# A change to a kernel

A Trainium2 kernel in Tile. Each change is traced through the code before it is run; then its result is given, and at the end why.

## The inputs

From the reference program:

~~~python
D_MODEL = 1024
BATCH = 1
SEQ = 512
DEPTH = 2
CHUNK = 64
QBLOCK = 128
N_A = DEPTH // 2
N_B = DEPTH - N_A
FOX_HEADS = 16
FOX_HEAD_DIM = 64
FOX_WIDTH = FOX_HEADS * FOX_HEAD_DIM
MLA_HEADS = 16
MLA_NOPE = 128
MLA_ROPE = 64
MLA_V = 128
KV_LORA = 256
Q_LORA = 768
ROPE_THETA = 10000.0
D_FF = 2816
CONV_W = 3
EPS = 1e-6
kernel_name = 'hybrid_fox_mla_yoco_convffn'
_drawn_inputs = setup_inputs
def setup_inputs(seed: int = 0) -> dict:
    key = jax.random.key(seed)
    ks = jax.random.split(key, 24)
    f32 = jnp.float32
    res = (2.0 * DEPTH) ** -0.5
    def nrm(k, shape, scale):
        return jax.random.normal(k, shape, f32) * scale
    def gain(k, shape):
        return 1.0 + 0.02 * jax.random.normal(k, shape, f32)
    w_fox_in = jnp.concatenate([
        nrm(ks[2], (N_A, D_MODEL, 3 * FOX_WIDTH), D_MODEL ** -0.5),
        nrm(ks[3], (N_A, D_MODEL, FOX_HEADS), 0.1 * D_MODEL ** -0.5)], axis=-1)
    return {
        'x': jax.random.normal(ks[0], (BATCH, SEQ, D_MODEL), f32),
        'fox_norm': gain(ks[1], (N_A, D_MODEL)),
        'w_fox_in': w_fox_in,
        'b_fox_f': jax.random.uniform(ks[4], (N_A, FOX_HEADS), f32, 1.0, 6.0),
        'w_fox_out': nrm(ks[5], (N_A, FOX_WIDTH, D_MODEL), FOX_WIDTH ** -0.5 * res),
        'kv_in_norm': gain(ks[6], (D_MODEL,)),
        'w_dkv': nrm(ks[7], (D_MODEL, KV_LORA + MLA_ROPE), D_MODEL ** -0.5),
        'kv_norm': gain(ks[8], (KV_LORA,)),
        'w_uk': nrm(ks[9], (KV_LORA, MLA_HEADS * MLA_NOPE), KV_LORA ** -0.5),
        'w_uv': nrm(ks[10], (KV_LORA, MLA_HEADS * MLA_V), KV_LORA ** -0.5),
        'mla_norm': gain(ks[11], (N_B, D_MODEL)),
        'w_dq': nrm(ks[12], (N_B, D_MODEL, Q_LORA), D_MODEL ** -0.5),
        'q_norm': gain(ks[13], (N_B, Q_LORA)),
        'w_uq': nrm(ks[14], (N_B, Q_LORA, MLA_HEADS * (MLA_NOPE + MLA_ROPE)), Q_LORA ** -0.5),
        'w_mla_out': nrm(ks[15], (N_B, MLA_HEADS * MLA_V, D_MODEL), (MLA_HEADS * MLA_V) ** -0.5 * res),
        'ffn_norm': gain(ks[16], (DEPTH, D_MODEL)),
        'w_ffn_in': nrm(ks[17], (DEPTH, D_MODEL, 2 * D_FF), D_MODEL ** -0.5),
        'ffn_conv_w': nrm(ks[18], (DEPTH, CONV_W, 2 * D_FF), CONV_W ** -0.5),
        'ffn_conv_b': nrm(ks[19], (DEPTH, 2 * D_FF), 0.01),
        'w_ffn_out': nrm(ks[20], (DEPTH, D_FF, D_MODEL), D_FF ** -0.5 * res),
        'final_norm': gain(ks[21], (D_MODEL,)),
    }
def setup_inputs(seed=0):
    import zlib
    import numpy as np
    out = dict(_drawn_inputs(seed))
    spreads = {}
    factors = {'fox_norm': 8.0,
     'kv_in_norm': 8.0,
     'kv_norm': 8.0,
     'mla_norm': 8.0,
     'q_norm': 8.0,
     'ffn_norm': 4.981,
     'ffn_conv_b': 8.0,
     'final_norm': 2.744}
    for name, (base, spread) in spreads.items():
        noise = np.random.default_rng([zlib.crc32(name.encode()), seed]).standard_normal(out[name].shape)
        drawn = base * np.exp(spread * noise) if base else spread * noise
        out[name] = __import__('jax').numpy.asarray(drawn.astype(out[name].dtype))
    for name, factor in factors.items():
        out[name] = (out[name] * factor).astype(out[name].dtype)
    return out
~~~

## The kernel

This version passes the check below.

~~~python
from contextlib import ExitStack
import concourse.bass as bass
import concourse.tile as tile
from concourse import mybir
from concourse._compat import with_exitstack
F32 = mybir.dt.float32
F32R = mybir.dt.float32r
AF = mybir.ActivationFunctionType
ALU = mybir.AluOpType
AX = mybir.AxisListType
PSUM = bass.MemoryType.PSUM
DRAM = bass.MemoryType.DRAM
P = 128
S = 512
NT = S // P
D = 1024
KD = D // P
DEPTH = 2
FH, FD = 16, 64
MH, MN, MR, MV = 16, 128, 64, 128
KVL, QL = 256, 768
KQ = QL // P
KL = KVL // P
DFF = 2816
KF = DFF // P
EPS = 1e-6
NEG = -1e38
BIG = 3e38
FSCALE = FD ** -0.5
MSCALE = (MN + MR) ** -0.5
G_FOX, G_FFN, G_KVIN, G_MLA, G_KV, G_Q, G_FIN, G_N = 0, 8, 24, 32, 40, 42, 48, 56
C_ID, C_MF, C_MM, C_COS, C_SIN, C_U, C_N = 0, 128, 640, 1152, 1664, 2176, 2688
R2 = 4
VCH = (0, 384, 768, 1040)
FOX_FILL = {12: (4, (0,) * 4), 13: ((0, 0, 1, 1), (1,) * 4), 14: ((0, 1, 2, 2), (2,) * 4), 15: ((2,), (3,) * 7)}
MLA_FILL = {13: ((), ((0, 6),)), 14: (((0, 6),), ((0, 2), (1, 1))), 15: (((0, 1), (1, 2)), ((1, 5),))}
FIN_POOL = (6, 7)
@with_exitstack
def tile_kernel(ctx, tc, xT_d, gains_d, bf_d, const_d, conv_d, wv_d, wq_d, wk_d, wfo_d,
                wdq_d, wdkv_d, wuqn_d, wuqr_d, wuk_d, wuv_d, wmo_d, wfi_d, wfu_d, out_d):
    nc = tc.nc
    v, a, g, pe = nc.vector, nc.scalar, nc.gpsimd, nc.tensor
    sp = ctx.enter_context(tc.tile_pool(name="sp", bufs=1))
    cp = ctx.enter_context(tc.tile_pool(name="cp", bufs=1))
    wp = ctx.enter_context(tc.tile_pool(name="wp", bufs=2))
    bp = ctx.enter_context(tc.tile_pool(name="bp", bufs=3))
    ps = ctx.enter_context(tc.tile_pool(name="ps", bufs=3, space=PSUM))
    dp = ctx.enter_context(tc.tile_pool(name="dp", bufs=1, space=DRAM))
    cnt = [0]
    def T(pool, shape, dt, tag, bufs=None):
        cnt[0] += 1
        kw = {} if bufs is None else {"bufs": bufs}
        return pool.tile(shape, dt, tag=tag, name=f"{tag}_{cnt[0]}", **kw)
    def acc():
        return T(ps, [P, 512], F32, "acc", 3)
    def att():
        return T(ps, [P, 512], F32, "att", 5)
    def r2():
        return T(cp, [P, 512], F32, "r2", R2)
    def big(k, name):
        return T(bp, [P, 8, 2, S], F32R, "big", 3)[:, :k]
    def f(ap):
        return ap.bitcast(F32)
    def mm3(out, w, x, start, stop):
        (wh, wl), (xh, xl) = w, x
        pe.matmul(out, wh, xh, start=start, stop=False)
        pe.matmul(out, wh, xl, start=False, stop=False)
        pe.matmul(out, wl, xh, start=False, stop=stop)
    def load_w(src, shape, gain=None, eng=None, into=None, pieces=1):
        n = 1
        for s in shape[1:]:
            n *= s
        raw = T(wp, [P, 1024], F32, "raw", 3)[:, :n]
        cuts = [slice(i * n // pieces, (i + 1) * n // pieces) for i in range(pieces)]
        for c in cuts:
            nc.sync.dma_start(raw[:, c], src[:, c])
        if gain is not None:
            k, c = gain
            r3 = raw.rearrange("p (k c) -> p k c", c=n // k)
            g.tensor_tensor(out=r3, in0=r3, in1=c.unsqueeze(2).to_broadcast([P, k, n // k]), op=ALU.mult)
        if into is None:
            into = T(wp, [P, 1024], F32R, "whi", 2), T(wp, [P, 1024], F32R, "wlo", 2)
        hi, lo = (t[:, :n] for t in into)
        for c in cuts:
            a.copy(hi[:, c], raw[:, c])
            (eng or v).tensor_tensor(out=lo[:, c], in0=raw[:, c], in1=f(hi[:, c]), op=ALU.subtract)
        names = " ".join(f"d{i}" for i in range(len(shape) - 1))
        kw = {f"d{i}": shape[i + 1] for i in range(len(shape) - 1)}
        pat = f"p ({names}) -> p {names}"
        return hi.rearrange(pat, **kw), lo.rearrange(pat, **kw)
    gains = sp.tile([P, G_N], F32, name="gains")
    nc.scalar.dma_start(gains, gains_d)
    def gain(base, k):
        return gains[:, base + k:base + k + 1]
    xT = cp.tile([P, KD, S], F32, name="xT")
    idf = cp.tile([P, P], F32, name="idf")
    nc.gpsimd.dma_start(idf, const_d[:, C_ID:C_ID + P])
    small = sp.tile([P, 8], F32, name="small")
    ones, mhalf, warm = small[:, 0:2], small[:, 2:2 + NT], small[:, 6:8]
    v.memset(ones, 1.0)
    ones_r = cp.tile([P, P], F32R, name="ones_r")
    v.memset(f(ones_r), 1.0)
    v.memset(mhalf, -0.5)
    a.activation(warm, ones, AF.Ln)
    class Squares:
        def __init__(self):
            self.sum = None
        def add(self, x_ap, eng, adder=None):
            sq = r2()
            if eng is a:
                a.activation(sq, x_ap, AF.Square)
            else:
                eng.tensor_tensor(out=sq, in0=x_ap, in1=x_ap, op=ALU.mult)
            if self.sum is None:
                self.sum = sq
            else:
                (adder or g).tensor_tensor(out=self.sum, in0=self.sum, in1=sq, op=ALU.add)
    def rstd_of(parts_, n, tiles=range(NT), pt=None):
        pt = att() if pt is None else pt
        m = len(tiles)
        for j, t_ in enumerate(parts_):
            for c, i in enumerate(tiles):
                pe.matmul(pt[:, 2 * c:2 * c + 2], t_[:, i * P:(i + 1) * P], ones, start=(j + c == 0),
                          stop=(j == len(parts_) - 1 and c == m - 1))
        r = T(sp, [P, NT], F32, "rstd", 2)[:, :m]
        v.tensor_scalar(out=r, in0=pt[:, 0:2 * m].rearrange("p (t two) -> p t two", two=2)[:, :, 0],
                        scalar1=1.0 / n, scalar2=EPS, op0=ALU.mult, op1=ALU.add)
        g.tensor_tensor(out=r, in0=r, in1=mhalf[:, :m], op=ALU.pow)
        return r
    def bcast_ps(r, m=NT):
        two = T(sp, [P, 2, NT], F32R, "two", 2)
        rh, rl = two[:, 0, :m], f(two[:, 1, :m])
        v.tensor_copy(rh, r)
        v.tensor_tensor(out=rl, in0=r, in1=f(rh), op=ALU.subtract)
        pt = att()[:, :m * P]
        for j, part in enumerate((f(rh), rl)):
            d = T(cp, [P, 512], F32R, "r2", R2)[:, :m * P]
            for i in range(m):
                v.tensor_scalar(out=d[:, i * P:(i + 1) * P], in0=idf, scalar1=part[:, i:i + 1], scalar2=None, op0=ALU.mult)
            pe.matmul(pt, ones_r, d, start=(j == 0), stop=(j == 1))
        return pt
    def bcast(r, R=None):
        pt = bcast_ps(r)
        if R is None:
            R = T(cp, [P, S], F32, "R", 1)
        a.copy(R, pt)
        return R
    def split_x(dst, k, src, gn):
        if gn is None:
            a.copy(dst[:, k, 0, :], src)
            v.tensor_tensor(out=dst[:, k, 1, :], in0=src, in1=f(dst[:, k, 0, :]), op=ALU.subtract)
        else:
            a.activation(dst[:, k, 0, :], src, AF.Copy, scale=gn)
            v.scalar_tensor_tensor(out=dst[:, k, 1, :], in0=src, scalar=gn, in1=f(dst[:, k, 0, :]),
                                   op0=ALU.mult, op1=ALU.subtract)
    def parts(t, k, sl=slice(None)):
        return t[:, k, 0, sl], t[:, k, 1, sl]
    def attn_scores(p_pool, passes, mask):
        nm = T(p_pool, [P, NT], F32, "nm", 2)
        l = T(p_pool, [P, NT], F32, "l", 2)
        rl = T(p_pool, [P, 16], F32, "rl", 2)[:, :NT]
        es, pts = [], [att() for _ in range(NT)]
        for i, j, first, last, lt, rt in passes():
            pe.matmul(pts[i][:, :(i + 1) * P], lt, rt, start=first, stop=last)
        for i in range(NT):
            n = (i + 1) * P
            e = T(p_pool, [P, n], F32, f"e{i}", 2)
            v.tensor_tensor_reduce(out=e, in0=pts[i][:, :n], in1=mask[:, S - n:], scale=-1.0, scalar=BIG,
                                   op0=ALU.add, op1=ALU.min, accum_out=nm[:, i:i + 1])
            es.append(e)
        def softmax():
            for i in range(NT):
                a.activation(es[i], es[i], AF.Exp, scale=-1.0, bias=nm[:, i:i + 1], accum_out=l[:, i:i + 1])
            v.reciprocal(rl, l)
            for i in range(NT):
                v.tensor_scalar(out=es[i], in0=es[i], scalar1=rl[:, i:i + 1], scalar2=None, op0=ALU.mult)
        return es, softmax
    def by_tile(of, order=None):
        every = [of(i, (i + 1) * P) for i in range(NT)]
        m = len(every[0])
        for js in (order or (range(m),)):
            for i in range(NT):
                for j in js:
                    yield (i, j, j == 0, j == m - 1, *every[i][j])
    def attn_pT(p_pool, es):
        out = []
        for j in range(NT):
            w = S - j * P
            pt = att()
            for i in range(j, NT):
                pe.transpose(out=pt[:, (i - j) * P:(i - j + 1) * P], in_=es[i][:, j * P:(j + 1) * P], identity=idf)
            hi = T(p_pool, [P, w], F32R, f"pth{j}", 1)
            lo = T(p_pool, [P, w], F32R, f"ptl{j}", 1)
            a.copy(hi, pt[:, :w])
            v.tensor_tensor(out=lo, in0=pt[:, :w], in1=f(hi), op=ALU.subtract)
            out.append((hi, lo))
        return out
    def out_tile(pt, loads, nk, src):
        k = 0
        for load, kn in loads:
            wh, wl = load()
            for kk in range(kn):
                mm3(pt, (wh[:, kk, :], wl[:, kk, :]), src(k), k == 0, k == nk - 1)
                k += 1
                yield
    def out_proj(tile_of, gbase):
        xs = big(KD, "xs")
        squares = Squares()
        for d in range(KD):
            pt, steps = tile_of(d)
            for _ in steps:
                pass
            v.tensor_tensor(out=xT[:, d, :], in0=pt, in1=xT[:, d, :], op=ALU.add)
            split_x(xs, d, xT[:, d, :], None if gbase is None else gain(gbase, d))
            squares.add(xT[:, d, :], a if d == KD - 1 else g)
        return xs, squares
    class Rstd:
        def __init__(self, squares):
            self.squares, self.step, self.R, self.todo = squares, 0, None, []
        def after(self, evacuate):
            if self.R is None:
                self.todo.append(evacuate)
                if self.step == 0:
                    self.r = rstd_of([self.squares.sum], D)
                else:
                    self.R = bcast(self.r)
                    for e in self.todo:
                        e(self.R)
                self.step += 1
            else:
                evacuate(self.R)
    def ffn(layer, xs, squares, gbase):
        with tc.tile_pool(name=f"ffn{layer}", bufs=1, reuse_waits="tile") as fp:
            conv = T(fp, [P, 192], F32, "conv", 1)[:, :KF * 8].rearrange("p (j b c) -> p j b c", b=2, c=4)
            nc.gpsimd.dma_start(conv, conv_d[layer])
            act = [big(8, "act0"), big(8, "act1"), T(fp, [P, KF - 16, 2, S], F32R, "act2", 1)]
            rstd = Rstd(squares)
            cs = {}
            def evacuate(j, b, pt, R):
                u = T(fp, [P, S], F32, "u", 3)
                v.tensor_tensor(out=u, in0=pt, in1=R, op=ALU.mult)
                cw = conv[:, j, b, :]
                c = cs[b] = T(fp, [P, S], F32, f"c{b}", 2)
                a.activation(c, u, AF.Identity, scale=cw[:, 2:3], bias=cw[:, 3:4])
                for s in (1, 2):
                    v.scalar_tensor_tensor(out=c[:, s:], in0=u[:, :S - s], scalar=cw[:, 2 - s:3 - s],
                                           in1=c[:, s:], op0=ALU.mult, op1=ALU.add)
                if b == 1:
                    sg = T(fp, [P, S], F32, "sg", 2)
                    a.activation(sg, cs[0], AF.Silu)
                    v.tensor_tensor(out=sg, in0=sg, in1=cs[1], op=ALU.mult)
                    split_x(act[j // 8], j % 8, sg, None)
            for j in range(KF):
                for b in range(2):
                    wh, wl = load_w(wfi_d[layer, j, b], [P, KD, P])
                    pt = acc()
                    for k in range(KD):
                        mm3(pt, (wh[:, k, :], wl[:, k, :]), parts(xs, k), k == 0, k == KD - 1)
                    rstd.after(lambda R, j=j, b=b, pt=pt: evacuate(j, b, pt, R))
            chunks = ((0, 8), (8, 8), (16, 6))
            def load(d, c):
                k0, kn = chunks[c]
                return load_w(wfu_d[layer, d, :, k0 * P:(k0 + kn) * P], [P, kn, P])
            def src(k):
                return parts(act[k // 8], k % 8)
            def tile_of(d):
                pt = acc()
                return pt, out_tile(pt, [(lambda c=c: load(d, c), chunks[c][1]) for c in range(3)], KF, src)
            if layer < DEPTH - 1:
                return out_proj(tile_of, gbase)
            squares = Squares()
            for d in range(KD - 1):
                pt, steps = tile_of(d)
                for _ in steps:
                    pass
                v.tensor_tensor(out=xT[:, d, :], in0=pt, in1=xT[:, d, :], op=ALU.add)
                squares.add(xT[:, d, :], g)
            d, H = KD - 1, S // 2
            pts = [acc()[:, :H] for _ in range(2)]
            tail = r2()
            def half(c, w, h, k0=0, k1=8):
                for kk in range(k0, min(k1, chunks[c][1])):
                    k = chunks[c][0] + kk
                    xh, xl = src(k)
                    sl = slice(h * H, (h + 1) * H)
                    mm3(pts[h], (w[0][:, kk, :], w[1][:, kk, :]), (xh[:, sl], xl[:, sl]), k == 0, k == KF - 1)
            def add(h):
                sl = slice(h * H, (h + 1) * H)
                v.tensor_tensor(out=xT[:, d, sl], in0=pts[h], in1=xT[:, d, sl], op=ALU.add)
                a.activation(tail[:, sl], xT[:, d, sl], AF.Square)
            def factors(h):
                return rstd_of([squares.sum, tail], D, tiles=range(h * NT // 2, (h + 1) * NT // 2))
            def spread(r):
                R = bcast_ps(r, NT // 2)
                Rs = r2()[:, :H]
                a.copy(Rs, R)
                return R, Rs
            def finish(h, R, Rs):
                sl = slice(h * H, (h + 1) * H)
                for i in range(0, KD, 2):
                    o = T(fp, [P, 2, H], F32, "o", 6)
                    for e in range(2):
                        if i + e in FIN_POOL:
                            g.tensor_tensor(out=o[:, e, :], in0=xT[:, i + e, sl], in1=Rs, op=ALU.mult)
                            a.activation(o[:, e, :], o[:, e, :], AF.Copy, scale=gain(G_FIN, i + e))
                        else:
                            v.scalar_tensor_tensor(out=o[:, e, :], in0=xT[:, i + e, sl], scalar=gain(G_FIN, i + e),
                                                   in1=R, op0=ALU.mult, op1=ALU.mult)
                    nc.sync.dma_start(out_d[i:i + 2, :, sl].rearrange("d p t -> p d t"), o)
            w = load(d, 0)
            half(0, w, 0)
            half(0, w, 1)
            ws = [load(d, c) for c in (1, 2)]
            half(1, ws[0], 0)
            half(2, ws[1], 0)
            add(0)
            half(1, ws[0], 1, 0, 4)
            r = factors(0)
            half(1, ws[0], 1, 4, 8)
            half(2, ws[1], 1, 0, 1)
            R = spread(r)
            half(2, ws[1], 1, 1, 6)
            add(1)
            r = factors(1)
            finish(0, *R)
            finish(1, *spread(r))
    with tc.tile_pool(name="fx", bufs=1, reuse_waits="tile") as fp:
        mask = T(fp, [P, S], F32, "mask", 1)
        bfb = T(fp, [P, 64], F32, "bfb", 1)[:, :FH]
        nc.gpsimd.dma_start(bfb, bf_d)
        xraw = big(KD, "xraw")
        V = T(bp, [P, NT, FH, 2 * FD], F32R, "big", 3)
        squares = Squares()
        def load_v(c, kp):
            if c == 2:
                nc.sync.dma_start(xT[:, 2 * kp, :], xT_d[2 * kp])
            w = load_w(wv_d[c][kp], [P, 2, VCH[c + 1] - VCH[c]], pieces=2 if (c, kp) == (2, 0) else 1)
            if c == 2:
                nc.sync.dma_start(xT[:, 2 * kp + 1, :], xT_d[2 * kp + 1])
            return w
        def mm_v(c, kp, w, pts):
            n = VCH[c + 1] - VCH[c]
            for kk in range(2):
                k = 2 * kp + kk
                if c == 2:
                    split_x(xraw, k, xT[:, k, :], gain(G_FOX, k))
                for t in range(NT):
                    xh, xl = parts(xraw, k, slice(t * P, (t + 1) * P))
                    o = pts[t][:, :n]
                    pe.matmul(o, xh, w[0][:, kk, :], start=(k == 0), stop=False)
                    pe.matmul(o, xh, w[1][:, kk, :], start=False, stop=False)
                    pe.matmul(o, xl, w[0][:, kk, :], start=False, stop=(k == KD - 1))
            if c == 2:
                for kk in range(2):
                    squares.add(xT[:, 2 * kp + kk, :], v if kk else a)
        def split_v(c, pts, rs):
            h0, h1 = VCH[c] // FD, min(VCH[c + 1], D) // FD
            for t in range(NT):
                vs = pts[t][:, :(h1 - h0) * FD].rearrange("p (h d) -> p h d", d=FD)
                vh = V[:, t, h0:h1, 0:FD]
                a.activation(vh, vs, AF.Copy, scale=rs[:, t:t + 1])
                v.scalar_tensor_tensor(out=V[:, t, h0:h1, FD:2 * FD], in0=vs, scalar=rs[:, t:t + 1], in1=f(vh),
                                       op0=ALU.mult, op1=ALU.subtract)
        def forget(pts, rs):
            z = T(fp, [P, NT, FH], F32, "z", 1)
            zn = T(fp, [P, NT, FH], F32, "zn", 1)
            for t in range(NT):
                v.scalar_tensor_tensor(out=z[:, t, :], in0=pts[t][:, D - VCH[2]:VCH[3] - VCH[2]],
                                       scalar=rs[:, t:t + 1], in1=bfb, op0=ALU.mult, op1=ALU.add)
            v.tensor_scalar(out=zn, in0=z, scalar1=-1.0, scalar2=None, op0=ALU.mult)
            v.tensor_tensor(out=zn, in0=z, in1=zn, op=ALU.max)
            v.tensor_scalar(out=z, in0=z, scalar1=0.0, scalar2=None, op0=ALU.min)
            a.activation(zn, zn, AF.Exp, scale=-1.0)
            a.activation(zn, zn, AF.Ln, bias=1.0)
            return z, zn
        cum_d = dp.tile([2, FH, 4, S], F32R, name="cum_d")
        def cumulate(z, zn):
            v.tensor_tensor(out=z, in0=z, in1=zn, op=ALU.subtract)
            cps = att()
            for t in range(NT):
                pe.matmul(cps[0:FH, t * P:S], z[:, t, :], U[:, 0:S - t * P], start=(t == 0), stop=(t == NT - 1))
            chi = T(fp, [P, S], F32R, "ptl0", 1)[0:FH]
            clo = T(fp, [P, S], F32R, "m1", 2)[0:FH]
            a.copy(chi, cps[0:FH, :])
            v.tensor_tensor(out=clo, in0=cps[0:FH, :], in1=f(chi), op=ALU.subtract)
            for r, src in ((0, chi), (1, clo)):
                nc.gpsimd.dma_start(cum_d[0, :, r, :], src)
                neg = T(fp, [P, S], F32R, "m2", 2)[0:FH]
                v.tensor_scalar(out=neg, in0=f(src), scalar1=-1.0, scalar2=None, op0=ALU.mult)
                nc.gpsimd.dma_start(cum_d[1, :, 2 + r, :], neg)
        def normalise(ks):
            for k in ks:
                t_ = r2()
                v.tensor_tensor(out=t_, in0=xT[:, k, :], in1=R, op=ALU.mult)
                split_x(xn, k, t_, gain(G_FOX, k))
        steps = [(c, kp) for c in (2, 0, 1) for kp in range(KD // 2)]
        w = load_v(*steps[0])
        U = T(fp, [P, S], F32, "e3", 2)
        nc.gpsimd.dma_start(U, const_d[:, C_U:C_U + S])
        nc.gpsimd.dma_start(mask, const_d[:, C_MF:C_MF + S])
        cst = T(fp, [P, S], F32R, "pth0", 1)[0:FH]
        v.memset(cst.bitcast(F32), 1.0)
        for r in (2, 3):
            nc.gpsimd.dma_start(cum_d[0, :, r, :], cst)
            nc.gpsimd.dma_start(cum_d[1, :, r - 2, :], cst)
        for i, (c, kp) in enumerate(steps):
            if kp == 0:
                pts = [acc() if t < (1 if c == 0 else 2) else att() for t in range(NT)]
            w_next = load_v(*steps[i + 1]) if i + 1 < len(steps) else None
            mm_v(c, kp, w, pts)
            w = w_next
            if (c, kp) == (2, 3):
                pts2 = pts
            elif (c, kp) == (0, 0):
                rs = rstd_of([squares.sum], D, pt=pts2[3][:, 504:512])
                split_v(2, pts2, rs)
            elif (c, kp) == (0, 1):
                zs = forget(pts2, rs)
                R = bcast(rs)
                xn = big(KD, "xn")
            elif (c, kp) == (0, 3):
                split_v(0, pts, rs)
                cumulate(*zs)
            elif c == 1:
                normalise((2 * kp, 2 * kp + 1))
        split_v(1, pts, rs)
        oT = big(KD, "oT")
        qs, ks = {}, {}
        def proj_q(j):
            wh, wl = load_w(wq_d[j], [P, KD, P], eng=g)
            pt = acc()
            for k in range(KD):
                mm3(pt, (wh[:, k, :], wl[:, k, :]), parts(xn, k), k == 0, k == KD - 1)
                if k < KD - 1:
                    yield
            for e in range(2):
                t1 = T(fp, [P, S], F32R, "t1", 4)
                t2 = T(fp, [P, S], F32R, "t2", 4)
                nc.gpsimd.dma_start(t2[64:68], cum_d[0, 2 * j + e])
                src = pt[64 * e:64 * e + 64, :]
                a.activation(t1[0:64], src, AF.Copy, scale=FSCALE)
                v.scalar_tensor_tensor(out=t1[64:128], in0=src, scalar=FSCALE, in1=f(t1[0:64]),
                                       op0=ALU.mult, op1=ALU.subtract)
                a.copy(t2[0:64], f(t1[0:64]))
                qs[2 * j + e] = t1, t2
            yield
        def proj_k(j):
            wh, wl = load_w(wk_d[j], [P, KD, P], eng=g)
            pt = acc()
            for k in range(KD):
                mm3(pt, (wh[:, k, :], wl[:, k, :]), parts(xn, k), k == 0, k == KD - 1)
                if k < KD - 1:
                    yield
            for e in range(2):
                m1 = T(fp, [P, S], F32R, "m1", 2)
                m2 = T(fp, [P, S], F32R, "m2", 2)
                nc.gpsimd.dma_start(m2[64:68], cum_d[1, 2 * j + e])
                src = pt[64 * e:64 * e + 64, :]
                a.copy(m1[0:64], src)
                v.tensor_tensor(out=m2[0:64], in0=src, in1=f(m1[0:64]), op=ALU.subtract)
                a.copy(m1[64:128], f(m1[0:64]))
                ks[2 * j + e] = m1, m2
            yield
        def scores(h):
            (t1, t2), (m1, m2) = qs.pop(h), ks.pop(h)
            def passes(i, n):
                sl = slice(i * P, (i + 1) * P)
                return [(t1[:, sl], m1[:, :n]), (t2[0:68, sl], m2[0:68, :n])]
            es_h, softmax = attn_scores(fp, lambda: by_tile(passes), mask)
            softmax()
            return es_h
        def values(h, pT, op_t):
            e = h % 2
            po = acc()
            for i in range(2):
                for j in range(NT):
                    pe.matmul(po[:, j * P:S], V[:, j, h, :], pT[j][i], start=(i + j == 0), stop=(i == 1 and j == NT - 1))
            tmp = r2()
            a.copy(tmp[0:64], po[64:128, :])
            v.tensor_tensor(out=op_t[64 * e:64 * e + 64, :], in0=po[0:64, :], in1=tmp[0:64], op=ALU.add)
        def wo_tile(d, pt, early):
            def load(c):
                tags = (("m1", 2), ("m2", 2)) if d == 4 else (("t1", 4), ("t2", 4))
                into = [T(fp, [P, S], F32R, t, n) for t, n in tags]
                return load_w(wfo_d[d, :, c * S:(c + 1) * S], [P, KD // 2, P], eng=g, into=into)
            loads = [(lambda c=c: load(c), KD // 2) for c in (0, 1)] if early else [(lambda: load_w(wfo_d[d], [P, KD, P]), KD)]
            return pt, out_tile(pt, loads, KD, lambda k: parts(oT, k))
        def fillers():
            for j in range(1, FH // 2):
                yield from proj_q(j)
                yield from proj_k(j)
        for u in (proj_q(0), proj_k(0)):
            for _ in u:
                pass
        es = {0: scores(0)}
        stream, ahead = fillers(), {}
        def fill(what):
            if isinstance(what, int):
                for _ in range(what):
                    next(stream)
            else:
                for d in what:
                    if d not in ahead:
                        ahead[d] = wo_tile(d, acc() if d < 2 else att(), d >= 2)
                    next(ahead[d][1])
        fill(12)
        for h in range(FH):
            if h + 1 < FH:
                es[h + 1] = scores(h + 1)
            fill(FOX_FILL.get(h, (4, 4))[0])
            pT = attn_pT(fp, es.pop(h))
            fill(FOX_FILL.get(h, (4, 4))[1])
            if h % 2 == 0:
                op_t = r2()
            values(h, pT, op_t)
            if h % 2:
                split_x(oT, h // 2, op_t, None)
        fill((4,) * 7)
        xs, squares = out_proj(lambda d: ahead[d] if d in ahead else wo_tile(d, acc(), False), G_FFN)
    xs, squares = ffn(0, xs, squares, None)
    with tc.tile_pool(name="ml", bufs=1, reuse_waits="tile") as mp:
        cosT = T(mp, [P, S], F32, "cosT", 1)
        sinT = T(mp, [P, S], F32, "sinT", 1)
        nc.gpsimd.dma_start(cosT, const_d[:, C_COS:C_COS + S])
        nc.gpsimd.dma_start(sinT, const_d[:, C_SIN:C_SIN + S])
        qc = T(bp, [P, KQ + KL, S], F32, "big", 3)
        rstd = Rstd(squares)
        def down(w_d, gbase, dst):
            wh, wl = load_w(w_d, [P, KD, P], gain=(KD, gains[:, gbase:gbase + KD]))
            pt = acc()
            for k in range(KD):
                mm3(pt, (wh[:, k, :], wl[:, k, :]), parts(xs, k), k == 0, k == KD - 1)
            rstd.after(lambda R: v.tensor_tensor(out=dst, in0=pt, in1=R, op=ALU.mult))
        def latents(base, nk, Rl, gbase):
            for k in range(nk):
                t_ = r2()
                v.tensor_tensor(out=t_, in0=qc[:, base + k, :], in1=Rl, op=ALU.mult)
                split_x(lat, base + k, t_, gain(gbase, k))
        def swapped(dst, src, sc):
            for i in range(4):
                o, x = slice(32 * i, 32 * i + 32), slice(32 * (i ^ 1), 32 * (i ^ 1) + 32)
                a.activation(dst[o], src[x], AF.Copy, scale=sc)
        def split_ps(dst, pt, sc):
            a.activation(dst[:, 0, :], pt, AF.Copy, scale=sc)
            v.scalar_tensor_tensor(out=dst[:, 1, :], in0=pt, scalar=sc, in1=f(dst[:, 0, :]),
                                   op0=ALU.mult, op1=ALU.subtract)
        rot, tns, kns, Vs = {}, {}, {}, {}
        def mm_lat(w, k0, n):
            pt = acc()
            for k in range(n):
                mm3(pt, (w[0][:, k, :], w[1][:, k, :]), parts(lat, k0 + k), k == 0, k == n - 1)
            return pt
        def mm_rope(j):
            return mm_lat(load_w(wuqr_d[j], [P, KQ, P], eng=g), 0, KQ)
        def turn(pt):
            c, t_ = r2(), r2()
            swapped(t_, pt, MSCALE)
            v.scalar_tensor_tensor(out=c, in0=pt, scalar=MSCALE, in1=cosT, op0=ALU.mult, op1=ALU.mult)
            def end():
                v.tensor_tensor(out=t_, in0=t_, in1=sinT, op=ALU.mult)
                v.tensor_tensor(out=c, in0=c, in1=t_, op=ALU.add)
                return c
            return end
        def split_rot(j, A):
            tr = T(mp, [P, 2, S], F32R, "tr", 1)
            for e in range(2):
                sl, ot = slice(64 * e, 64 * e + 64), slice(64 - 64 * e, 128 - 64 * e)
                a.copy(tr[sl, e, :], A[sl])
                v.tensor_tensor(out=tr[ot, e, :], in0=A[sl], in1=f(tr[sl, e, :]), op=ALU.subtract)
            rot[j] = tr
        def proj_q(h):
            pt = mm_lat(load_w(wuqn_d[h], [P, KQ, P], eng=g), 0, KQ)
            tns[h] = T(mp, [P, 2, S], F32R, "tn", 2)
            split_ps(tns[h], pt, MSCALE)
        def proj_k(h):
            pt = mm_lat(load_w(wuk_d[h], [P, KL, P], eng=g), KQ, KL)
            kns[h] = T(mp, [P, 2, S], F32R, "kn", 2)
            split_ps(kns[h], pt, 1.0)
        def proj_v(j):
            wh, wl = load_w(wuv_d[j], [P, KL, 2 * MV], eng=g)
            Vp = T(mp, [P, NT, 2, 2 * MV], F32R, "Vp", 1)
            for t in range(NT):
                o = acc()[:, :2 * MV]
                for k in range(KL):
                    xh, xl = parts(lat, KQ + k, slice(t * P, (t + 1) * P))
                    pe.matmul(o, xh, wh[:, k, :], start=(k == 0), stop=False)
                    pe.matmul(o, xh, wl[:, k, :], start=False, stop=False)
                    pe.matmul(o, xl, wh[:, k, :], start=False, stop=(k == KL - 1))
                a.copy(Vp[:, t, 0, :], o)
                v.tensor_tensor(out=Vp[:, t, 1, :], in0=o, in1=f(Vp[:, t, 0, :]), op=ALU.subtract)
            Vs[j] = Vp
        def mscores(h):
            tr, tn, kn, e = rot[h // 2], tns.pop(h), kns.pop(h), h % 2
            def passes(i, n):
                sl = slice(i * P, (i + 1) * P)
                return [(tn[:, 0, sl], kn[:, 0, :n]), (tn[:, 0, sl], kn[:, 1, :n]), (tn[:, 1, sl], kn[:, 0, :n]),
                        (tr[:, e, sl], mr[:, 0, :n]), (tr[:, e, sl], mr[:, 1, :n])]
            return attn_scores(mp, lambda: by_tile(passes, (range(3), range(3, 5))), mask)
        def mvalues(h, pT):
            e, Vp = h % 2, Vs[h // 2]
            po = acc()
            for i, c in ((0, 0), (0, 1), (1, 0)):
                for j in range(NT):
                    pe.matmul(po[:, j * P:S], Vp[:, j, c, e * MV:(e + 1) * MV], pT[j][i], start=(i + j + c == 0),
                              stop=(i == 1 and j == NT - 1))
            split_ps(oTs[h // 8][:, h % 8], po, 1.0)
        lat = big(KQ + KL, "lat")
        squares = Squares()
        mr = T(mp, [P, 2, S], F32R, "mr", 1)
        for j in range(KQ):
            down(wdq_d[j], G_MLA, qc[:, j, :])
            if j:
                for i in ((0, 1) if j == 1 else (j,)):
                    squares.add(qc[:, i, :], a, v if j == KQ - 1 else g)
        a.activation(warm, qc[:, KQ - 1, 0:2], AF.Exp, scale=0.0)
        kr = T(mp, [P, 2, S], F32, "kn", 2)
        krt, krs = kr[:, 0, :], kr[:, 1, :]
        down(wdkv_d[KL], G_KVIN, krt)
        r = rstd_of([squares.sum], QL)
        down(wdkv_d[0], G_KVIN, qc[:, KQ, :])
        Rq = bcast(r, T(mp, [P, S], F32, "e3", 2))
        latents(0, KQ - 2, Rq, G_Q)
        swapped(krs, krt, 1.0)
        g.tensor_tensor(out=krt, in0=krt, in1=cosT, op=ALU.mult)
        g.tensor_tensor(out=krs, in0=krs, in1=sinT, op=ALU.mult)
        g.tensor_tensor(out=krt, in0=krt, in1=krs, op=ALU.add)
        down(wdkv_d[1], G_KVIN, qc[:, KQ + 1, :])
        mask = T(cp, [P, S], F32, "R", 1)
        nc.gpsimd.dma_start(mask, const_d[:, C_MM:C_MM + S])
        squares = Squares()
        for k in range(KL):
            squares.add(qc[:, KQ + k, :], a, v)
        latents(KQ - 2, 2, Rq, G_Q + KQ - 2)
        a.copy(mr[:, 0, :], krt)
        g.tensor_tensor(out=mr[:, 1, :], in0=krt, in1=f(mr[:, 0, :]), op=ALU.subtract)
        end = turn(mm_rope(0))
        r = rstd_of([squares.sum], KVL)
        proj_q(0)
        latents(KQ, KL, bcast(r, T(mp, [P, S], F32, "e3", 2)), G_KV)
        split_rot(0, end())
        proj_q(1)
        proj_k(0)
        proj_k(1)
        oTs = [big(8, "oT0"), big(8, "oT1")]
        def mo_tile(d, pt):
            return pt, out_tile(pt, [(lambda c=c: load_w(wmo_d[d, :, c * D:(c + 1) * D], [P, 8, P]), 8) for c in (0, 1)],
                                MH, lambda k: parts(oTs[k // 8], k % 8))
        ahead = {}
        def fill(d, n):
            if d not in ahead:
                ahead[d] = mo_tile(d, acc() if d == 0 else att())
            for _ in range(n):
                next(ahead[d][1])
        es, softmax = {}, {}
        def begin(h):
            es[h], softmax[h] = mscores(h)
        begin(0)
        softmax[0]()
        proj_k(2)
        proj_q(2)
        for h in range(MH):
            more, even = h + 2 < MH, h % 2 == 0
            if even and more:
                end = turn(mm_rope(h // 2 + 1))
            if h + 1 < MH:
                begin(h + 1)
            if not even and more:
                proj_q(h + 2)
            fill_mla = MLA_FILL.get(h, ((), ()))
            for d, n in fill_mla[0]:
                fill(d, n)
            pT = attn_pT(mp, es.pop(h))
            if even:
                proj_v(h // 2)
                if more:
                    split_rot(h // 2 + 1, end())
            if h + 1 < MH:
                softmax[h + 1]()
            if h + 3 < MH:
                proj_k(h + 3)
                if not even:
                    proj_q(h + 3)
            for d, n in fill_mla[1]:
                fill(d, n)
            mvalues(h, pT)
        xs, squares = out_proj(lambda d: ahead[d] if d in ahead else mo_tile(d, acc()), G_FFN + KD)
    ffn(1, xs, squares, None)
def _constants():
    import numpy as np
    c = np.zeros((P, C_N), np.float32)
    i, j = np.arange(P)[:, None], np.arange(P)[None, :]
    c[:, C_ID:C_ID + P] = i == j
    c[:, C_MF + S - P:C_MF + S] = np.where(j <= i, 0.0, NEG)
    c[:, C_MM + S - 64:C_MM + S] = np.where(i < 64, NEG, 0.0)
    pos = np.arange(S, dtype=np.float32)
    inv = (np.float32(10000.0) ** (-np.arange(0, MR, 2, dtype=np.float32) / np.float32(MR))).astype(np.float32)
    ang = (inv[:, None] * pos[None, :]).astype(np.float32)
    cos, sin = np.cos(ang.astype(np.float64)), np.sin(ang.astype(np.float64))
    c[:, C_COS:C_COS + S] = np.concatenate([cos] * 4)
    c[:, C_SIN:C_SIN + S] = np.concatenate([-sin, sin] * 2)
    c[:, C_U:C_U + S] = i <= np.arange(S)[None, :]
    return c
def _layout(a):
    import numpy as np
    a = {k: np.asarray(x) for k, x in a.items()}
    def cols(w, c0, n):
        k = w.shape[0] // P
        return np.ascontiguousarray(w[:, c0:c0 + n].reshape(k, P, n).transpose(1, 0, 2)).reshape(P, k * n)
    def tiles(w, n=P):
        return np.stack([cols(w, c, n) for c in range(0, w.shape[1], n)])
    def vec(x):
        return x.reshape(-1, P).T
    o = {}
    o["xT"] = np.ascontiguousarray(a["x"][0].T).reshape(KD, P, S)
    o["gains"] = np.concatenate([vec(a["fox_norm"][0]), vec(a["ffn_norm"]), vec(a["kv_in_norm"]), vec(a["mla_norm"][0]),
                                 vec(a["kv_norm"]), vec(a["q_norm"][0]), vec(a["final_norm"])], axis=1)
    o["bf"] = np.broadcast_to(a["b_fox_f"], (P, FH))
    o["const"] = _constants()
    cw = np.concatenate([a["ffn_conv_w"], a["ffn_conv_b"][:, None]], axis=1)
    o["conv"] = cw.reshape(DEPTH, 4, 2, KF, P).transpose(0, 4, 3, 2, 1)
    w = a["w_fox_in"][0]
    wv = w[:, 2 * D:]
    for c in range(3):
        n = VCH[c + 1] - VCH[c]
        o[f"wv{c}"] = np.stack([cols(wv[2 * P * k:2 * P * (k + 1)], VCH[c], n) for k in range(KD // 2)])
    o["wq"] = tiles(w[:, :D])
    o["wk"] = tiles(w[:, D:2 * D])
    o["wfo"] = tiles(a["w_fox_out"][0])
    o["wdq"] = tiles(a["w_dq"][0])
    wd = a["w_dkv"]
    o["wdkv"] = tiles(np.concatenate([wd, wd[:, KVL:]], axis=1))
    uq = a["w_uq"][0].reshape(QL, MH, MN + MR)
    o["wuqn"] = tiles(uq[:, :, :MN].reshape(QL, MH * MN))
    o["wuqr"] = tiles(uq[:, :, MN:].reshape(QL, MH * MR))
    o["wuk"] = tiles(a["w_uk"])
    o["wuv"] = tiles(a["w_uv"], 2 * MV)
    o["wmo"] = tiles(a["w_mla_out"][0])
    o["wfi"] = np.stack([np.stack([tiles(x[:, :DFF]), tiles(x[:, DFF:])], axis=1) for x in a["w_ffn_in"]])
    o["wfu"] = np.stack([tiles(x) for x in a["w_ffn_out"]])
    return {k: np.ascontiguousarray(x, dtype=np.float32) for k, x in o.items()}
_ORDER = ["xT", "gains", "bf", "const", "conv", "wv", "wq", "wk", "wfo", "wdq", "wdkv", "wuqn", "wuqr", "wuk", "wuv", "wmo",
          "wfi", "wfu"]
def kernel(**inputs):
    import numpy as np
    import concourse.bacc as bacc
    from concourse.bass_utils import run_bass_kernel_spmd
    arrays = _layout(inputs)
    nc = bacc.Bacc("TRN2", target_bir_lowering=False, num_devices=1)
    aps = {}
    for name, x in arrays.items():
        aps[name] = nc.dram_tensor(f"in_{name}", x.shape, F32, kind="ExternalInput").ap()
    aps["wv"] = [aps[f"wv{c}"] for c in range(3)]
    out = nc.dram_tensor("out_xT", (KD, P, S), F32, kind="ExternalOutput").ap()
    with tile.TileContext(nc) as tc:
        tile_kernel(tc, *[aps[n] for n in _ORDER], out)
    r = run_bass_kernel_spmd(nc, [{f"in_{n}": x for n, x in arrays.items()}], core_ids=[0])
    got = r.results[0]["out_xT"]
    return np.ascontiguousarray(got.reshape(D, S).T)[None]
~~~

## The check

Each version is built for the chip and then run in the instruction-level simulator with its race detector on. The run must end, and the outputs must be finite and agree with the reference within bounds. A version can fail by a data race, a semaphore race, a deadlock, NaN or inf, wrong values, a read of memory that it has not written, or a refusal by the build. The simulator fills memory that was never written with NaN and refuses most reads of bytes that still belong to an earlier tile. Tile gives a tile its slot at its first write; tiles of one tag take their slots in the order in which the code first writes them, while other ready work may be reordered; a deadlock over slots is found when the kernel is built.

## Change 1, to the kernel above

~~~diff
--- before.py
+++ after.py
@@ -98,8 +98,8 @@
     small = sp.tile([P, 8], F32, name="small")
     ones, mhalf, warm = small[:, 0:2], small[:, 2:2 + NT], small[:, 6:8]
     v.memset(ones, 1.0)
-    ones_r = cp.tile([P, P], F32R, name="ones_r")
-    v.memset(f(ones_r), 1.0)
+    onesP = cp.tile([P, P], F32, name="onesP")
+    v.memset(onesP, 1.0)
     v.memset(mhalf, -0.5)
     a.activation(warm, ones, AF.Ln)
     class Squares:
@@ -128,16 +128,10 @@
         g.tensor_tensor(out=r, in0=r, in1=mhalf[:, :m], op=ALU.pow)
         return r
     def bcast_ps(r, m=NT):
-        two = T(sp, [P, 2, NT], F32R, "two", 2)
-        rh, rl = two[:, 0, :m], f(two[:, 1, :m])
-        v.tensor_copy(rh, r)
-        v.tensor_tensor(out=rl, in0=r, in1=f(rh), op=ALU.subtract)
-        pt = att()[:, :m * P]
-        for j, part in enumerate((f(rh), rl)):
-            d = T(cp, [P, 512], F32R, "r2", R2)[:, :m * P]
-            for i in range(m):
-                v.tensor_scalar(out=d[:, i * P:(i + 1) * P], in0=idf, scalar1=part[:, i:i + 1], scalar2=None, op0=ALU.mult)
-            pe.matmul(pt, ones_r, d, start=(j == 0), stop=(j == 1))
+        d, pt = r2()[:, :m * P], att()[:, :m * P]
+        v.tensor_tensor(out=d.rearrange("p (i t) -> p i t", i=m), in0=idf.unsqueeze(1).to_broadcast([P, m, P]),
+                        in1=r.unsqueeze(2).to_broadcast([P, m, P]), op=ALU.mult)
+        pe.matmul(pt, onesP, d, start=True, stop=True)
         return pt
     def bcast(r, R=None):
         pt = bcast_ps(r)
@@ -216,17 +210,18 @@
         return xs, squares
     class Rstd:
         def __init__(self, squares):
-            self.squares, self.step, self.R, self.todo = squares, 0, None, []
+            self.squares, self.steps, self.R, self.todo = squares, 0, None, []
+        def step(self):
+            self.steps += 1
+            if self.steps == KD + 3:
+                self.r = rstd_of([self.squares.sum], D)
+            if self.steps == 2 * KD + 2:
+                self.R = bcast(self.r)
+                for e in self.todo:
+                    e(self.R)
         def after(self, evacuate):
             if self.R is None:
                 self.todo.append(evacuate)
-                if self.step == 0:
-                    self.r = rstd_of([self.squares.sum], D)
-                else:
-                    self.R = bcast(self.r)
-                    for e in self.todo:
-                        e(self.R)
-                self.step += 1
             else:
                 evacuate(self.R)
     def ffn(layer, xs, squares, gbase):
@@ -256,6 +251,7 @@
                     pt = acc()
                     for k in range(KD):
                         mm3(pt, (wh[:, k, :], wl[:, k, :]), parts(xs, k), k == 0, k == KD - 1)
+                        rstd.step()
                     rstd.after(lambda R, j=j, b=b, pt=pt: evacuate(j, b, pt, R))
             chunks = ((0, 8), (8, 8), (16, 6))
             def load(d, c):
@@ -525,11 +521,15 @@
         nc.gpsimd.dma_start(sinT, const_d[:, C_SIN:C_SIN + S])
         qc = T(bp, [P, KQ + KL, S], F32, "big", 3)
         rstd = Rstd(squares)
-        def down(w_d, gbase, dst):
+        def down(w_d, gbase, dst, between=()):
             wh, wl = load_w(w_d, [P, KD, P], gain=(KD, gains[:, gbase:gbase + KD]))
             pt = acc()
+            between = dict(between)
             for k in range(KD):
                 mm3(pt, (wh[:, k, :], wl[:, k, :]), parts(xs, k), k == 0, k == KD - 1)
+                rstd.step()
+                if k in between:
+                    between[k]()
             rstd.after(lambda R: v.tensor_tensor(out=dst, in0=pt, in1=R, op=ALU.mult))
         def latents(base, nk, Rl, gbase):
             for k in range(nk):
@@ -554,8 +554,8 @@
             return mm_lat(load_w(wuqr_d[j], [P, KQ, P], eng=g), 0, KQ)
         def turn(pt):
             c, t_ = r2(), r2()
+            v.scalar_tensor_tensor(out=c, in0=pt, scalar=MSCALE, in1=cosT, op0=ALU.mult, op1=ALU.mult)
             swapped(t_, pt, MSCALE)
-            v.scalar_tensor_tensor(out=c, in0=pt, scalar=MSCALE, in1=cosT, op0=ALU.mult, op1=ALU.mult)
             def end():
                 v.tensor_tensor(out=t_, in0=t_, in1=sinT, op=ALU.mult)
                 v.tensor_tensor(out=c, in0=c, in1=t_, op=ALU.add)
@@ -609,16 +609,20 @@
         mr = T(mp, [P, 2, S], F32R, "mr", 1)
         for j in range(KQ):
             down(wdq_d[j], G_MLA, qc[:, j, :])
-            if j:
-                for i in ((0, 1) if j == 1 else (j,)):
+            if j > 1:
+                for i in ((0, 1, 2) if j == 2 else (j,)):
                     squares.add(qc[:, i, :], a, v if j == KQ - 1 else g)
         a.activation(warm, qc[:, KQ - 1, 0:2], AF.Exp, scale=0.0)
         kr = T(mp, [P, 2, S], F32, "kn", 2)
         krt, krs = kr[:, 0, :], kr[:, 1, :]
-        down(wdkv_d[KL], G_KVIN, krt)
-        r = rstd_of([squares.sum], QL)
-        down(wdkv_d[0], G_KVIN, qc[:, KQ, :])
-        Rq = bcast(r, T(mp, [P, S], F32, "e3", 2))
+        norm = {}
+        def q_sums():
+            norm["q"] = rstd_of([squares.sum], QL)
+        def q_factors():
+            norm["R"] = bcast(norm["q"], T(mp, [P, S], F32, "e3", 2))
+        down(wdkv_d[KL], G_KVIN, krt, {2: q_sums})
+        down(wdkv_d[0], G_KVIN, qc[:, KQ, :], {0: q_factors})
+        Rq = norm["R"]
         latents(0, KQ - 2, Rq, G_Q)
         swapped(krs, krt, 1.0)
         g.tensor_tensor(out=krt, in0=krt, in1=cosT, op=ALU.mult)
@@ -627,14 +631,15 @@
         down(wdkv_d[1], G_KVIN, qc[:, KQ + 1, :])
         mask = T(cp, [P, S], F32, "R", 1)
         nc.gpsimd.dma_start(mask, const_d[:, C_MM:C_MM + S])
-        squares = Squares()
+        kv_sq = []
         for k in range(KL):
-            squares.add(qc[:, KQ + k, :], a, v)
+            kv_sq.append(r2())
+            a.activation(kv_sq[k], qc[:, KQ + k, :], AF.Square)
         latents(KQ - 2, 2, Rq, G_Q + KQ - 2)
         a.copy(mr[:, 0, :], krt)
         g.tensor_tensor(out=mr[:, 1, :], in0=krt, in1=f(mr[:, 0, :]), op=ALU.subtract)
         end = turn(mm_rope(0))
-        r = rstd_of([squares.sum], KVL)
+        r = rstd_of(kv_sq, KVL)
         proj_q(0)
         latents(KQ, KL, bcast(r, T(mp, [P, S], F32, "e3", 2)), G_KV)
         split_rot(0, end())
~~~

### Trace

1. The hunks in order.
 - `ones_r` (F32R) becomes `onesP` (F32), both [128,128] in pool `cp`.
 - `bcast_ps` drops tag `two` and its two `d` tiles. It now writes one F32 `d` of tag `r2` with one broadcast multiply, then runs one fp32 matmul into one `att` bank.
 - `Rstd` gets a method `step()` and a counter `steps`. The sum is emitted at step 11 and the spread at step 18.
 - `ffn` calls `rstd.step()` after each `mm3`.
 - `down` does the same, and takes a map `between` of callbacks.
 - `turn` writes `c` before `t_`.
 - The squares of `qc` blocks 0 and 1 move from j=1 to j=2. `q_sums` and `q_factors` move inside two `down` calls.
 - The two kv squares become separate `r2` tiles, and `rstd_of(kv_sq, KVL)` sums them in PSUM.

2. Names. Is `ones_r` still read anywhere? Its only reader was `pe.matmul(pt, ones_r, d, ...)`, which is gone. `onesP` is filled by `v.memset(onesP, 1.0)` before any broadcast. `self.step` was an integer attribute; it is now `self.steps`, so the method is not shadowed.

3. Operands of the new multiply. `d` is [128, m*128], viewed as [128,m,128]. `idf.unsqueeze(1)` repeats the identity m times. `r` is [128,m], and `r.unsqueeze(2)` repeats each value along 128 columns. Element (p,i,t) is therefore idf[p,t]*r[p,i], which the old per-tile `tensor_scalar` also built, once per part. `unsqueeze(2).to_broadcast` already appears in `load_w`, and whole tiles already take AP methods, as in `f(hi)`. Both inputs are in SBUF and start at partition 0, so the different-quadrant case in the Trainium skill's VectorE page does not arise.

4. The matmul. `onesP` and `d` are both F32, with at most 512 fp32 output columns, which is one 2 KiB bank. `cumulate` already runs an F32 matmul with a moving width of 512 at t=0. Column (i,t) sums 127 zeros and r[t,i], so the value lands on all 128 partitions. The hi/lo split existed to carry r through F32R operands; with F32 operands it has no remaining work. Precision is not reduced by the printed change.

5. `Rstd` in `ffn`, by hand. (0,0) covers steps 1–8, and its evacuation joins `todo`. (0,1) covers 9–16; at 11 `rstd_of` is emitted, and its evacuation also joins. (1,0) reaches 17 and 18, where `bcast` sets `R` and evacuates (0,0), then (0,1). Its own `after` then finds `R` set and evacuates directly. `cs[0]` and `cs[1]` are filled in the order b=0, b=1, so the b=1 body reads the right pair. The last trip is step 352; neither equality fires again.

6. Could three accumulators deadlock? `acc` has 3 slots. At step 18 they hold (0,0), (0,1) and the open (1,0). The broadcast takes an `att` slot, not `acc`. (1,1) needs a fourth first write, and gets it once (0,0) is evacuated, which depends on `r`, `d`, the broadcast matmul and the copy into `R`, all emitted before (1,1). There is no cycle.

7. A start flag is now issued in the middle of an open accumulation. Does it disturb (1,0)? The Trainium skill's PSUM page limits a `first_mm` clear to the bank holding the output and the quadrants written. The sum and the broadcast target an `att` tile, a different bank from the open `acc` tile. The same holds for `q_sums` at k=2 and `q_factors` at k=0.

8. `down` in the MLA part. j=0 gives steps 1–8, j=1 gives 9–16, j=2 reaches 18. `qc` blocks 0 and 1 are therefore written inside `down` of j=2, and block 2 by its closing `after`. The squares at j=2 read (0,1,2) after all three writes; this is what `if j > 1` allows. j=5 adds the last with adder `v`. Each call has its own `dst` and `pt`, so the deferred lambdas do not alias.

9. `q_sums` runs at k=2 of `down(wdkv_d[KL])`, after the sum of six squares has been emitted. `q_factors` reads `norm["q"]` one call later, and `norm["R"]` is read after that. The tile `e3` keeps its shape and count. The tensor queue may stall on the squares, but these need only evacuated `down` results whose matmuls are earlier.

10. The `r2` tag is the tight place, with 4 slots. First writes in order: `kv_sq[0]`, `kv_sq[1]`, two `t_` of `latents(KQ - 2, 2, ...)`, then `c`, `t_` of `turn`, then `d`. The two squares now live until `rstd_of(kv_sq, KVL)`, which comes after `turn`. Is a slot held in a circle? After the latents finish, the live set is the two squares, `c` and `t_`: exactly 4. Should `c` instead wait for a square's slot, the release comes from the sum's matmuls. These need the squares and an `att` tile, and at worst sit on the tensor queue behind `mm_rope(0)`, whose inputs are `lat` blocks and weights. None needs `c`. `d` then follows the squares' release, and `latents(KQ, KL, ...)` cycles through the two remaining slots while `c` and `t_` wait for `end()`. The circle does not exist.

11. `rstd_of(kv_sq, KVL)`: two parts by four tiles. Only j+c=0 starts; the other columns find clear bits and overwrite, then part 1 accumulates. `factors` already passes two parts this way. The divisor stays 256.

12. `turn` reorders two readers of one PSUM bank, on VectorE and ScalarE. Tile serializes same-bank accesses by two engines within a tensor. `c` and `t_` are separate tiles, so swapping the two writes changes no value, and the first-write order now matches the creation order.

13. The final `spread`: live `r2` tiles are `squares.sum`, `tail`, `d` and `Rs`, which is 4 where two `d` tiles were used before. With m=2, `d` and `pt` are 256 wide and `Rs` is `[:, :H]`, also 256. After `factors(1)` the sum and tail are free, so the second spread has room even while the first `Rs` is read.

14. Weighing. No fault was found. The riskiest new access is the pair of `kv_sq` tiles held across `turn` in four `r2` slots; `r = rstd_of(kv_sq, KVL)` frees them without depending on `c` or `t_`. The residual risk is an unseen builder rule on the doubly broadcast multiply. The forecast is that the version should pass.

Verdict before the run: it passes the check (chance of passing: 88 in 100).

### Result

The version passed the check. It also gave the right result on a Trainium2 chip.

## Why change 1 passed

A near version read memory that it had not written, or went out of bounds:

~~~text
RuntimeError: Attempt to read data for sbuf tensor big_1056_5330 (id: 830) accessed memory that's potentially conflicting with
  - big_671_2839 (line 53, id: 499)
~~~

From that version to this one:

~~~diff
--- before.py
+++ after.py
@@ -610,6 +610,6 @@
         for j in range(KQ):
             down(wdq_d[j], G_MLA, qc[:, j, :])
-            if j:
-                for i in ((0, 1) if j == 1 else (j,)):
+            if j > 1:
+                for i in ((0, 1, 2) if j == 2 else (j,)):
                     squares.add(qc[:, i, :], a, v if j == KQ - 1 else g)
         a.activation(warm, qc[:, KQ - 1, 0:2], AF.Exp, scale=0.0)
~~~

The easiest place to break is the read of `qc[:, 0, :]` and `qc[:, 1, :]` by `squares.add`. The j=1 call of `down` no longer evacuates the first two blocks when it ends. `rstd.after` puts them in `todo`, and `self.R = bcast(self.r)` with the loop over `todo` runs only at `self.steps == 2 * KD + 2`, that is 18. The calls for j=0 and j=1 use up steps 1 to 16, so step 18 falls at k=1 of the j=2 call. Until then nothing has written `qc`.

`if j > 1` with `(0, 1, 2) if j == 2` places the reads after that write, and block 2 is written by its own closing `after`.

The near version kept `if j:` and `(0, 1) if j == 1`, so its squares of blocks 0 and 1 were emitted before any write to `qc`. Its message names a `big` tile read over bytes of an earlier `big` tile; `qc` carries that tag, and it is the only `big` tile that the differing lines read, so it is the tile read. The rule comes from the checker's stated behaviour: a tile takes its slot at its first write, and most reads of bytes still belonging to an earlier tile are refused. In the kernel before the change, the broadcast ran in `after` of j=1, which wrote both blocks before that line.

The trace in hindsight. The forecast was right. Step 8 decided it: it counts step 18 into the j=2 call and has the squares read blocks 0, 1 and 2 after all three writes, "this is what `if j > 1` allows". Step 14 named the `kv_sq` pair in four `r2` slots as the riskiest access, while the near version broke on `qc`, already closed in step 8. The run settles for the build and the simulator, and the chip result for values, the doubts of steps 3, 4 and 10: the doubly broadcast multiply, the F32 broadcast matmul and the slot count. Step 14's doubt about an unseen builder rule is settled too.

To carry over. When a change defers evacuations until a counter reaches a value, compute which loop trip that value falls in, and check that every later line reading those blocks is emitted after that trip's write.
